# A change to a kernel

A Trainium2 kernel in raw Bass. Each change is traced through the code before it is run; then its result is given, and at the end why.

## The inputs

From the reference program:

~~~python
D_MODEL = 1024
BATCH = 1
SEQ = 1024
DEPTH = 1
DEC_BATCH = 1
DEC_SEQ = 32
PAST_LEN = 1024
CHUNK = 64
Q_BLOCK = 128
HEAD_DIM = 64
FOX_HEADS = 8
DSA_HEADS = 8
DSA_KV_HEADS = 2
IDX_HEADS = 4
IDX_DIM = 64
IDX_TOPK_MAX = 256
ROPE_THETA = 500000.0
ROT_DIM = HEAD_DIM // 4
FOX_WIDTH = FOX_HEADS * HEAD_DIM
DSA_WIDTH = DSA_HEADS * HEAD_DIM
DSA_KV_WIDTH = DSA_KV_HEADS * HEAD_DIM
MIX_WIDTH = FOX_WIDTH + DSA_WIDTH
D_FF = -(-8 * D_MODEL // (3 * 256)) * 256
ALPHA = (2 * DEPTH) ** 0.25
BETA = (8 * DEPTH) ** -0.25
LN_EPS = 1e-5
FORGET_BIAS_INIT = 3.0
IN_SIZES = (FOX_WIDTH, FOX_WIDTH, FOX_WIDTH, FOX_HEADS,
            DSA_WIDTH, DSA_KV_WIDTH, DSA_KV_WIDTH, IDX_HEADS * IDX_DIM, IDX_DIM, IDX_HEADS)
IN_WIDTH = sum(IN_SIZES)
IN_VALUE_PARTS = (2, 6)
kernel_name = "fox_dsa_hybrid_stream_step"
_drawn_inputs = setup_inputs
def setup_inputs(seed: int = 0) -> dict:
    key = jax.random.key(seed)
    ks = jax.random.split(key, 20)
    f32 = jnp.float32
    n = lambda k, s: jax.random.normal(k, s, f32)
    x_prompt = n(ks[0], (BATCH, SEQ, D_MODEL))
    x_sample = n(ks[1], (DEC_BATCH, DEC_SEQ, D_MODEL))
    cache_fox_k = n(ks[2], (DEPTH, DEC_BATCH, PAST_LEN, FOX_HEADS, HEAD_DIM))
    cache_fox_v = n(ks[3], (DEPTH, DEC_BATCH, PAST_LEN, FOX_HEADS, HEAD_DIM)) * BETA
    cache_fox_logf = jax.nn.log_sigmoid(FORGET_BIAS_INIT + n(ks[4], (DEPTH, DEC_BATCH, PAST_LEN, FOX_HEADS)))
    cache_dsa_k = n(ks[5], (DEPTH, DEC_BATCH, PAST_LEN, DSA_KV_HEADS, HEAD_DIM))
    cache_dsa_v = n(ks[6], (DEPTH, DEC_BATCH, PAST_LEN, DSA_KV_HEADS, HEAD_DIM)) * BETA
    cache_idx_k = n(ks[7], (DEPTH, DEC_BATCH, PAST_LEN, IDX_DIM))
    col_scale = jnp.concatenate([jnp.full((sz,), BETA if i in IN_VALUE_PARTS else 1.0, f32)
                                 for i, sz in enumerate(IN_SIZES)])
    w_in = n(ks[8], (DEPTH, D_MODEL, IN_WIDTH)) * D_MODEL ** -0.5 * col_scale
    b_forget = FORGET_BIAS_INIT + 0.5 * n(ks[9], (DEPTH, FOX_HEADS))
    w_out = n(ks[10], (DEPTH, MIX_WIDTH, D_MODEL)) * MIX_WIDTH ** -0.5 * BETA
    ln1_g = 1.0 + 0.05 * n(ks[11], (DEPTH, D_MODEL))
    ln1_b = 0.02 * n(ks[12], (DEPTH, D_MODEL))
    w_gate = n(ks[13], (DEPTH, D_MODEL, D_FF)) * D_MODEL ** -0.5
    w_up = n(ks[14], (DEPTH, D_MODEL, D_FF)) * D_MODEL ** -0.5 * BETA
    w_down = n(ks[15], (DEPTH, D_FF, D_MODEL)) * D_FF ** -0.5 * BETA
    ln2_g = 1.0 + 0.05 * n(ks[16], (DEPTH, D_MODEL))
    ln2_b = 0.02 * n(ks[17], (DEPTH, D_MODEL))
    return {"x_prompt": x_prompt, "x_sample": x_sample,
            "cache_fox_k": cache_fox_k, "cache_fox_v": cache_fox_v, "cache_fox_logf": cache_fox_logf,
            "cache_dsa_k": cache_dsa_k, "cache_dsa_v": cache_dsa_v, "cache_idx_k": cache_idx_k,
            "w_in": w_in, "b_forget": b_forget, "w_out": w_out, "ln1_g": ln1_g, "ln1_b": ln1_b,
            "w_gate": w_gate, "w_up": w_up, "w_down": w_down, "ln2_g": ln2_g, "ln2_b": ln2_b}
def setup_inputs(seed=0):
    import zlib
    import numpy as np
    out = dict(_drawn_inputs(seed))
    spreads = {}
    factors = {'cache_fox_k': 2.694,
     'cache_fox_logf': 8.0,
     'cache_dsa_k': 3.407,
     'cache_idx_k': 3.069,
     'ln1_b': 2.841,
     'ln2_b': 2.88}
    for name, (base, spread) in spreads.items():
        noise = np.random.default_rng([zlib.crc32(name.encode()), seed]).standard_normal(out[name].shape)
        drawn = base * np.exp(spread * noise) if base else spread * noise
        out[name] = __import__('jax').numpy.asarray(drawn.astype(out[name].dtype))
    for name, factor in factors.items():
        out[name] = (out[name] * factor).astype(out[name].dtype)
    return out
~~~

## The kernel

This version passes the check below. Parts that the changes do not touch are left out, as marked.

~~~python
import concourse.bass as bass
from concourse import mybir
F32 = mybir.dt.float32
F32R = mybir.dt.float32r
# ... lines 5 to 10 stand in the diff
ACT = mybir.ActivationFunctionType
P = 128
D = 1024
KD = D // P
SEQ, NEW, PAST = 1024, 32, 1024
ROWS = SEQ + NEW
NT = SEQ // P
TILES = [(t, t * P, P) for t in range(NT)] + [(NT, SEQ, NEW)]
KEYS_S = PAST + NEW
HD = 64
FOX_H, DSA_H, KV_H, IDX_H = 8, 8, 2, 4
ROT = HD // 4
HALF = ROT // 2
CHUNK = 64
TOPK = 256
D_FF = -(-8 * D // (3 * 256)) * 256
ALPHA = 2.0 ** 0.25
LN_EPS = 1e-5
SCALE = HD ** -0.5
BIG = 1e30
LOWEST = -3e38
C_FQ, C_FK, C_FV = 0, 512, 1024
C_FF = 1536
C_DQ = C_FF + FOX_H
C_DK = C_DQ + DSA_H * HD
C_DV = C_DK + KV_H * HD
C_IQ = C_DV + KV_H * HD
C_IK = C_IQ + IDX_H * HD
C_IW = C_IK + HD
IN_WIDTH = C_IW + IDX_H
TC = ROWS // 3
NCH = 3
SEG = []
_at = 0
for _t in range(TOPK // P, NT):
    SEG.append((_t, _at, P, (_t + 1) * P))
    _at += (_t + 1) * P
SEG.append((NT, _at, NEW, KEYS_S))
SCORES = _at + KEYS_S
NSEG = len(SEG)
ON_DVE = [(3, 2), (4, 0)]
ON_ACT = [(6,), (5, 1)]
COL = {j: i for i, j in enumerate(j for part in range(2) for j in ON_DVE[part] + ON_ACT[part])}
SETS = [slice(0, 3), slice(3, NSEG)]
ACT_COLS = [slice(2, 3), slice(5, 7)]
N_ACT = sum(len(x) for x in ON_ACT)
BITS = 16
def f32(ap):
    return ap.bitcast(F32)
class Places:
    def __init__(self, nc, start, end):
        self.nc, self.at, self.end = nc, start, end
    def __call__(self, name, shape, dt):
        n = 2 if dt in (BF16, FP16) else 4
        for s in shape[1:]:
            n *= s
        t = self.nc.alloc_sbuf_tensor_at(name, shape, dt, offset=self.at)
# ... lines 68 to 114 left out
GROUPS = [("ix", [(C_IQ, IX + IDX_H), (C_FF, FOX_H)], False),
# ... lines 116 to 121 left out
FK = [g[0] for g in GROUPS].index("fk")
# ... lines 123 to 143 left out
    for part in (lower, upper):
        sp.dma_start(f32(k_hi[part, cols]), f32(c["kT_hi"][lower, c_, cols])).then_inc(c["stacked_even"], 16)
        sp.dma_start(f32(k_lo[part, cols]), f32(c["kT_lo"][lower, c_, cols])).then_inc(c["stacked_even"], 16)
def stack_odd(sp, c, c_):
    lower, upper, cols = slice(0, HD), slice(HD, P), slice(0, SEQ)
    for to, of in (("qT_hi", "qT_lo"), ("kT_hi", "kT_hi"), ("kT_lo", "kT_lo")):
        sp.dma_start(f32(c[to][lower, c_, cols]), f32(c[of][upper, c_, cols])).then_inc(c["stacked_odd"], 16)
def project(nc, d, c):
    from contextlib import ExitStack
    with ExitStack() as ctx:
        def sem(name):
            return ctx.enter_context(nc.semaphore(name))
        tr, rest, end = c["t_region"], c["rest"], c["end"]
        pl = Places(nc, rest, end)
        x_hi = pl("x_hi", [P, KD, ROWS], F32R)
        x_lo = pl("x_lo", [P, KD, ROWS], F32R)
        first = Places(nc, pl.at, pl.at + 4 * KD * 256)
        w_hi = [pl(f"w_hi{s}", [P, KD, 256], F32R) for s in range(2)]
        second = Places(nc, pl.at, pl.at + 4 * KD * 256)
        w_lo = [pl(f"w_lo{s}", [P, KD, 256], F32R) for s in range(2)]
        third = Places(nc, pl.at, pl.at + 4 * KD * 256)
        w_raw = pl("w_raw", [P, KD, 256], F32)
        c["stack0"] = [first("stack0_q", [P, SEQ], F32R), first("stack0_k_hi", [P, SEQ], F32R),
                       second("stack0_k_lo", [P, SEQ], F32R)]
        ones = Places(nc, second.at, second.end)("ones", [FOX_H, SEQ], F32)
        c["key_bias0"] = second("key_bias0", [P, SEQ], F32)
        negc = third("negc", [FOX_H, SEQ], F32)
        lf_past = c["lf_past"] = third("lf_past", [FOX_H, PAST], F32)
        half = tr + (rest - tr) // 2
        a = Places(nc, tr, half)
        x_raw = a("x_raw", [P, KD, ROWS], F32)
        a = Places(nc, tr, half)
        ix_row = a("ix_row", [P, NT + 1, IX + HD], F32)
        relu = [a(f"relu{s}", [P, KEYS_S], F32) for s in range(2)]
        past_ik = a("past_ik", [P, PAST], F32)
        b = Places(nc, half, rest)
        iT_hi = b("iT_hi", [P, 3, ROWS], F32R)
        iT_lo = b("iT_lo", [P, 3, ROWS], F32R)
        iT_new = b("iT_new", [P, 3, NEW], F32)
        above_buf = Places(nc, half, rest)("above_top", [P, KEYS_S], F32)
        b = Places(nc, half, rest)
        w0_raw = b("w0_raw", [P, KD, width(0)], F32)
        w0_hi = b("w0_hi", [P, KD, width(0)], F32R)
        w0_lo = b("w0_lo", [P, KD, width(0)], F32R)
        stage = [pl(f"stage{s}", [P, TC], F32) for s in range(NSTAGE)]
        iwff = pl("iwff", [P, NT + 1, IDX_H + FOX_H], F32)
        zf = pl("zf", [P, NT + 1, FOX_H], F32)
        az = pl("az", [P, NT + 1, FOX_H], F32)
        lz = pl("lz", [P, NT + 1, FOX_H], F32)
        bf = pl("b_forget_rows", [P, FOX_H], F32)
        cos = pl("cos", [P, NT + 1, HALF], F32)
        sin = pl("sin", [P, NT + 1, HALF], F32)
        ra = pl("rope_a", [P, IDX_H + 1, HALF], F32)
        rb = pl("rope_b", [P, IDX_H + 1, HALF], F32)
        rc = pl("rope_c", [P, IDX_H + 1, HALF], F32)
# ... lines 199 to 220 stand in the diff
        unit_done, unit_out = sem("unit_done"), sem("unit_out")
        roped = sem("roped")
        t_lo_done = sem("t_lo_done")
        stage_free = [sem(f"stage_free{s}") for s in range(NSTAGE)]
        small_loaded, past_loaded = sem("small_loaded"), sem("past_loaded")
        consts, rope_step = sem("consts"), sem("rope_step")
        i_tr, i_hi, i_lo, i_new = sem("i_tr"), sem("i_hi"), sem("i_lo"), sem("i_new")
        i_qk, i_relu, i_sum = sem("i_qk"), sem("i_relu"), sem("i_sum")
        z_done, l_done, logf_done = sem("z_done"), sem("l_done"), sem("logf_done")
        step = sem("step")
        key_done, planes_done = sem("key_done"), sem("planes_done")
        aim = [sem("aim_x"), sem("aim_y")]
        act_counted, top_set, above_done = sem("act_counted"), sem("top_set"), sem("above_done")
        rest_done, low_set, side_done = sem("rest_done"), sem("low_set"), sem("side_done")
        bank_step = sem("rows_out")
        ranked, lfT_done = sem("ranked"), sem("lfT_done")
        c_done, bias_stored = c["c_done"], c["bias_stored"]
        block = ctx.enter_context(nc.Block())
        x_rows = d["xT"].rearrange("(k p) n -> k p n", p=P)
        w_cols = d["w_in"].rearrange("(k p) n -> p k n", p=P)
        def weights(g):
            return (w0_raw, w0_hi, w0_lo) if g == 0 else (w_raw, w_hi[g % 2], w_lo[g % 2])
        def hi_plane(j):
            _, at, rows, L = SEG[j]
            return score[0:rows, at:at + L].bitcast(I16)[:, 0:L]
        def lo_plane(j):
            _, at, rows, L = SEG[j]
            return score[0:rows, at:at + L].bitcast(U16)[:, L:2 * L]
        def key(j):
            _, at, rows, L = SEG[j]
            return score[0:rows, at:at + L]
        def above(j):
            buf = key_buf[:, :].bitcast(F32) if MASKED.index(j) % 2 else above_buf[:, :]
            return buf[0:SEG[j][2], 0:SEG[j][3]]
        def side(j):
            _, at, rows, L = SEG[j]
            return score[0:rows, at:at + L].bitcast(BF16)[:, 0:L]
        def flags(i, j):
            at = i * KEYS_S
            return key_buf[0:SEG[j][2], :].bitcast(BF16)[:, at:at + SEG[j][3]]
        def ranks(j):
            if j % 2 and j > 1 or j == NSEG - 1:
                return w_raw[0:SEG[j][2], :, :].rearrange("p k n -> p (k n)")[:, 0:SEG[j][3]]
# ... lines 264 to 270 stand in the diff
            return (0, 2, 3, 4, 1)[(u - AFTER[0]) % 5]
        def bank(u, rows, n):
            b = bank_number(u)
            return pj[0:rows, b, 0:n] if b < 2 else pi[0:rows, 512 * (b + 1):512 * (b + 1) + n]
        def before_in_bank(u):
            return max((v for v in range(u) if bank_number(v) == bank_number(u)), default=None)
        def loads_of(g):
            return 16 * sum(len(GROUPS[i][1]) for i in range(1, g + 1))
        def stage_value(i):
            return sum({"dkv": 32, "fq": 0}.get(GROUPS[UNITS[STAGED[j]][0]][0], 16)
                       for j in range(i % NSTAGE, i + 1, NSTAGE))
        def aims(p, r):
            return p * (BITS + 1) + r + 1
        def counts_by(p, r, part):
            return (p * BITS + r) * N_ACT + (len(ON_ACT[0]) if part == 0 else N_ACT)
        MASKED = ON_ACT[0] + ON_ACT[1] + ON_DVE[0] + ON_DVE[1]
        def ready_in_slot(u):
            k = u - AFTER[0]
            rows = sum(not GROUPS[UNITS[v][0]][2] for v in AFTER)
            return (4 * min(k, rows) + 5 * max(0, k - rows) + 4) // 3
        IDX = [(j, h) for j in range(NSEG) for h in range(IDX_H)]
        last = OF_GROUP[1][IX_GAP]
        BEFORE, BETWEEN = range(last), last
        PIECES = range(len(IDX) // PARTS * PARTS)
        FILLERS = range(last + 1, last + 1 + len(IDX) // PARTS)
        AFTER = range(FILLERS[-1] + 1, len(UNITS))
        @block.sync
        def _(sp):
            def load_w(g):
                if g >= 2:
                    sp.wait_ge(w_hi_done, g)
                    sp.wait_ge(w_lo_done, g)
                at = 0
                for c0, n in GROUPS[g][1]:
                    sp.dma_start(weights(g)[0][:, :, at:at + n], w_cols[:, :, c0:c0 + n])\
                        .then_inc(w_loaded, 16)
                    at += n
            (c0, n0), (c1, n1) = GROUPS[0][1]
            sp.dma_start(w0_raw[:, :, n0:n0 + n1], w_cols[:, :, c1:c1 + n1]).then_inc(w0_loaded, 16)
            for k in range(KD):
                sp.dma_start(w0_raw[:, k, 0:n0], w_cols[:, k, c0:c0 + n0]).then_inc(x_loaded[k], 16)
                sp.dma_start(x_raw[:, k, :], x_rows[k]).then_inc(x_loaded[k], 16)
            sp.dma_start(cos[:, :, :], d["cos"]).then_inc(small_loaded, 16)
            sp.dma_start(sin[:, :, :], d["sin"]).then_inc(small_loaded, 16)
            sp.dma_start(bf[:, :], d["b_forget"].partition_broadcast(P)).then_inc(small_loaded, 16)
            load_w(1)
            sp.wait_ge(x_lo_done, KD)
            for r in range(2):
                sp.dma_start(past_ik[r * HD:(r + 1) * HD, :], d["past_ikT"]).then_inc(past_loaded, 16)
            n_out = 0
            for g in range(NG):
                name = GROUPS[g][0]
                if g + 2 < NG:
                    load_w(g + 2)
                for u in OF_GROUP[g]:
                    _, t, ch = UNITS[u]
                    if GROUPS[g][2]:
                        s = STAGED.index(u) % NSTAGE
# ... lines 329 to 335 left out
                    if u in ROPED:
                        sp.wait_ge(roped, ROPED.index(u) + 1)
# ... lines 338 to 344 left out
                    i = STAGED.index(u)
# ... lines 346 to 349 left out
                    else:
                        c0 = GROUPS[g][1][0][0] - (C_DQ if name == "dq" else C_FV)
                        sp.dma_start(d[name][r0:r0 + rows, c0:c0 + 256], s[0:rows, 0:256])\
                            .then_inc(stage_free[i % NSTAGE], 16)
                if g == NG - 2:
                    sp.wait_ge(t_lo_done, TRANS.index(OF_GROUP[g][-1]) + 1)
# ... lines 356 to 377 left out
        def _(act):
# ... lines 379 to 385 left out
            def copy_out(u):
# ... lines 387 to 389 left out
                if u in STAGED:
                    i = STAGED.index(u)
                    if i >= NSTAGE:
                        act.wait_ge(stage_free[i % NSTAGE], stage_value(i - NSTAGE))
                        if STAGED[i - NSTAGE] in TRANS:
                            act.wait_ge(t_lo_done, TRANS.index(STAGED[i - NSTAGE]) + 1)
# ... lines 396 to 411 left out
                else:
                    dst, n = stage[i % NSTAGE][0:rows, 0:256], 256
                nc.scalar.copy(dst, bank(u, rows, n)).then_inc(unit_out, 1)
            def index_hi():
                for t, r0, rows in TILES:
                    act.wait_ge(i_tr, t + 1)
                    src = pi[:, (t % 6) * 512:(t % 6) * 512 + 3 * P].rearrange("p (a r) -> p a r", a=3)
                    nc.scalar.copy(iT_hi[:, :, r0:r0 + rows], src[:, :, 0:rows]).then_inc(i_hi, 1)
            def planes(j):
                rows, L = SEG[j][2:]
                act.wait_ge(key_done, j + 1)
                halves = key_buf[0:rows, 0:L]
                nc.scalar.copy(hi_plane(j), halves.bitcast(I16)[:, 1:2 * L:2])
                nc.scalar.copy(lo_plane(j), halves.bitcast(U16)[:, 0:2 * L:2]).then_inc(planes_done, 1)
            def index_relu():
                act.wait_ge(z_done, 1)
                nc.scalar.activation(az[:, :, :], az[:, :, :], ACT.Exp, scale=-1.0).then_inc(l_done, 1)
                act.wait_ge(l_done, 1)
                nc.scalar.activation(lz[:, :, :], az[:, :, :], ACT.Ln, bias=1.0).then_inc(l_done, 1)
                for n, (j, h) in enumerate(IDX):
                    _, _, rows, L = SEG[j]
                    act.wait_ge(i_qk, n + 1)
                    if n >= 2:
                        act.wait_ge(i_sum, n - 1)
                    o = 1536 * (n % 2)
                    nc.scalar.activation(relu[n % 2][0:rows, 0:L], pi[0:rows, o:o + L], ACT.Relu)\
                        .then_inc(i_relu, 1)
                    if n in PIECES[PARTS - 1::PARTS]:
                        take(FILLERS[n // PARTS])
                    if h == 1 and j >= 1:
                        planes(j - 1)
                planes(NSEG - 1)
            act.wait_ge(w0_loaded, 16)
            for k in range(KD):
                act.wait_ge(x_loaded[k], loaded_at[k] + 32)
                last = nc.scalar.copy(w0_hi[:, k, :], w0_raw[:, k, :])
                if k == KD - 1:
                    last.then_inc(w_hi_done, 1)
                nc.scalar.copy(x_hi[:, k, :], x_raw[:, k, :]).then_inc(x_hi_done, 1)
            split_w(1)
            act.wait_ge(x_lo_done, KD)
            def take(u):
                g = UNITS[u][0]
                if u == OF_GROUP[g][0] and 1 <= g < NG - 1:
                    split_w(g + 1)
                copy_out(u)
            for u in BEFORE:
                take(u)
            index_hi()
            take(BETWEEN)
            index_relu()
            left, counts = list(AFTER), [0]
            def evacuate(k):
                while left and ready_in_slot(left[0]) <= k:
                    take(left.pop(0))
# ... lines 467 to 473 stand in the diff
                counts[0] += 1
            act.wait_ge(i_relu, len(IDX))
            act.wait_ge(planes_done, NSEG)
            for p, plane in enumerate((hi_plane, key)):
                for r in range(BITS):
                    for part in range(2):
# ... lines 480 to 486 stand in the diff
                    act.wait_ge(top_set, 1)
                    for i, j in enumerate(MASKED):
                        if i >= 2:
                            act.wait_ge(rest_done, i - 1)
                        col = slice(COL[j], COL[j] + 1)
                        nc.scalar.activation(above(j), hi_plane(j), ACT.Identity, scale=65536.0,
                                             bias=top_value[0:SEG[j][2], col]).then_inc(above_done, 1)
                        if i in (2, 5):
                            evacuate(2 * BITS + i // 4)
            act.wait_ge(low_set, 2)
            for j in range(NSEG):
                rows = SEG[j][2]
                nc.scalar.activation(side(j), key(j), ACT.Sign, scale=-1.0, bias=low[0:rows, COL[j]:COL[j] + 1],
                                     accum_out=sides[0:rows, j:j + 1]).then_inc(side_done, 1)
                evacuate((2 * BITS + 1) * 2 + j // 2)
            for u in left:
                take(u)
        @block.gpsimd
        def _(pool):
            ident16, causal16, corner = c["ident16"], c["causal16"], c["corner"]
            nc.gpsimd.memset(ident[:, :], 0.0).then_inc(rope_step, 1)
            nc.gpsimd.memset(causal16[:, :], 0.0).then_inc(rope_step, 1)
            pool.wait_ge(rope_step, 2)
            nc.gpsimd.affine_select(out=ident[:, :], in_=ident[:, :], compare_op=ALU.not_equal, fill=1.0,
                                    base=0, pattern=[[-1, P]], channel_multiplier=1).then_inc(consts, 1)
            nc.gpsimd.affine_select(out=causal16[:, :], in_=causal16[:, :], compare_op=ALU.is_ge, fill=-BIG,
                                    base=0, pattern=[[-1, P]], channel_multiplier=1).then_inc(consts, 1)
            pool.wait_ge(consts, 2)
            nc.gpsimd.tensor_copy(ident16[:, :], ident[:, :]).then_inc(consts, 1)
            nc.gpsimd.memset(corner[:, :], 0.0).then_inc(rope_step, 1)
            nc.gpsimd.memset(iwff[:, :, :], 0.0).then_inc(consts, 1)
            pool.wait_ge(rope_step, 3)
            nc.gpsimd.memset(corner[0:CHUNK, 2 * P - CHUNK:2 * P], -BIG).then_inc(consts, 1)
            steps = [3]
            def split_w(g):
                n = width(g)
                pool.wait_ge(w_hi_done, g + 1)
                raw, hi, lo = weights(g)
                nc.gpsimd.tensor_tensor(lo[:, :, 0:n], raw[:, :, 0:n], f32(hi[:, :, 0:n]), ALU.subtract)\
                    .then_inc(w_lo_done, 1)
            def rope(view, t, rows, heads):
                x1, x2 = view[:, :, 0:HALF], view[:, :, HALF:ROT]
                co = cos[0:rows, t, :].unsqueeze(1).broadcast_to((rows, heads, HALF))
                si = sin[0:rows, t, :].unsqueeze(1).broadcast_to((rows, heads, HALF))
                for out, x, y in ((ra, x1, co), (rb, x2, si), (rc, x2, co), (rd, x1, si)):
                    nc.gpsimd.tensor_tensor(out[0:rows, 0:heads, :], x, y, ALU.mult).then_inc(rope_step, 1)
                steps[0] += 4
                pool.wait_ge(rope_step, steps[0])
                nc.gpsimd.tensor_tensor(x1, ra[0:rows, 0:heads, :], rb[0:rows, 0:heads, :], ALU.subtract)\
                    .then_inc(rope_step, 1)
                steps[0] += 1
                return nc.gpsimd.tensor_tensor(x2, rc[0:rows, 0:heads, :], rd[0:rows, 0:heads, :], ALU.add)
            split_w(1)
            pool.wait_ge(small_loaded, 48)
            for g in range(NG):
# ... lines 542 to 544 left out
                for u in OF_GROUP[g]:
                    _, t, ch = UNITS[u]
                    if GROUPS[g][2]:
# ... lines 548 to 550 left out
                        nc.gpsimd.tensor_tensor(lo[:, m, ch * TC:(ch + 1) * TC], stage[STAGED.index(u) % NSTAGE][:, :],
# ... lines 552 to 560 left out
                    elif name == "dq":
                        view = stage[STAGED.index(u) % NSTAGE][0:rows, 0:256].rearrange("p (h e) -> p h e", e=HD)
                        heads = 4
                    else:
                        view = stage[STAGED.index(u) % NSTAGE][0:rows, 0:P].rearrange("p (h e) -> p h e", e=HD)
# ... lines 566 to 574 left out
                    pool.wait_ge(roped, ROPED.index(u) + 1)
# ... lines 576 to 578 left out
        def _(pe):
# ... lines 580 to 607 left out
            def index_transposes():
                pe.wait_ge(consts, 5)
                for t, r0, rows in TILES:
# ... lines 611 to 614 left out
                    for a_ in range(3):
                        mm = nc.tensor.transpose(pi[:, o + a_ * P:o + a_ * P + rows],
                                                 ix_row[0:rows, t, a_ * P:(a_ + 1) * P], ident[0:rows, 0:rows])
                    mm.then_inc(i_tr, 1)
            def index_scores():
# ... lines 620 to 622 left out
                for n, (j, h) in enumerate(IDX):
                    t, _, rows, L = SEG[j]
# ... lines 625 to 628 left out
                    if t < NT:
                        qs = slice(t * P, t * P + P)
                        for k0 in range(0, L, 512):
                            ks = slice(k0, min(L, k0 + 512))
                            out = pi[:, o + ks.start:o + ks.stop]
# ... lines 634 to 636 left out
                    else:
                        for k0 in range(0, PAST, 512):
                            nc.tensor.matmul(pi[0:NEW, o + k0:o + k0 + 512], iT_new[part, q, :],
                                             past_ik[part, k0:k0 + 512], start=True, stop=True)
                        mm = nc.tensor.matmul(pi[0:NEW, o + PAST:o + KEYS_S], iT_new[part, q, :],
# ... lines 642 to 657 left out
            for t, r0, rows in TILES:
                mm = nc.tensor.transpose(pi[0:FOX_H, r0:r0 + rows], c["logf"][0:rows, t, :], ident[0:rows, 0:rows])
# ... lines 660 to 664 left out
        def _(dve):
            def key_of(j):
                t, at, rows, L = SEG[j]
                bits, k = score[0:rows, at:at + L].bitcast(I32), key_buf[0:rows, 0:L]
# ... lines 669 to 671 left out
                settled()
                nc.vector.tensor_tensor(k, k, bits, ALU.bitwise_xor).then_inc(key_done, 1)
            n = [0]
            def did(ins):
                n[0] += 1
                ins.then_inc(step, 1)
            def settled():
                dve.wait_ge(step, n[0])
            for k in range(KD):
                dve.wait_ge(x_hi_done, k + 1)
                last = nc.vector.tensor_tensor(w0_lo[:, k, :], w0_raw[:, k, :], f32(w0_hi[:, k, :]), ALU.subtract)
                if k == KD - 1:
                    last.then_inc(w_lo_done, 1)
                nc.vector.tensor_tensor(x_lo[:, k, :], x_raw[:, k, :], f32(x_hi[:, k, :]), ALU.subtract)\
                    .then_inc(x_lo_done, 1)
            dve.wait_ge(consts, 2)
            for j in range(4):
                did(nc.vector.tensor_copy(c["causal_s16"][j * NEW:(j + 1) * NEW, :], c["causal16"][0:NEW, 0:NEW]))
            dve.wait_ge(small_loaded, 48)
            dve.wait_ge(unit_out, OF_GROUP[0][-1] + 1)
            did(nc.vector.tensor_tensor(zf[:, :, :], iwff[:, :, IDX_H:IDX_H + FOX_H],
                                        bf[:, :].unsqueeze(1).broadcast_to((P, NT + 1, FOX_H)), ALU.add))
            settled()
            nc.vector.scalar_tensor_tensor(az[:, :, :], zf[:, :, :], -1.0, zf[:, :, :], ALU.mult, ALU.max)\
                .then_inc(z_done, 1)
            for t, r0, rows in TILES:
                dve.wait_ge(i_hi, t + 1)
                src = pi[:, (t % 6) * 512:(t % 6) * 512 + 3 * P].rearrange("p (a r) -> p a r", a=3)
                nc.vector.tensor_tensor(iT_lo[:, :, r0:r0 + rows], src[:, :, 0:rows],
                                        f32(iT_hi[:, :, r0:r0 + rows]), ALU.subtract).then_inc(i_lo, 1)
            dve.wait_ge(i_lo, NT + 1)
            nc.vector.tensor_tensor(iT_new[:, :, :], f32(iT_hi[:, :, SEQ:ROWS]), f32(iT_lo[:, :, SEQ:ROWS]),
                                    ALU.add).then_inc(i_new, 1)
            dve.wait_ge(l_done, 2)
            nc.vector.scalar_tensor_tensor(c["logf"][:, :, :], zf[:, :, :], 0.0, lz[:, :, :], ALU.min,
                                           ALU.subtract).then_inc(logf_done, 1)
            for i, (j, h) in enumerate(IDX):
                t, at, rows, L = SEG[j]
                dve.wait_ge(i_relu, i + 1)
                w = iwff[0:rows, t, h:h + 1]
                out, r = score[0:rows, at:at + L], relu[i % 2][0:rows, 0:L]
                if h == 0:
                    nc.vector.tensor_scalar(out, r, w, 0.0, ALU.mult, ALU.add).then_inc(i_sum, 1)
                    continue
                dve.wait_ge(i_sum, i)
                nc.vector.scalar_tensor_tensor(out, r, w, out, ALU.mult, ALU.add).then_inc(i_sum, 1)
                if h == IDX_H - 1:
                    dve.wait_ge(i_sum, i + 1)
                    if t < NT:
                        did(nc.vector.memset(score[0:CHUNK, at + L - CHUNK:at + L], LOWEST))
                        settled()
                    key_of(j)
            def one(j, x):
                return x[0:SEG[j][2], COL[j]:COL[j] + 1]
            counted = []
# ... lines 727 to 733 stand in the diff
            def reach(p, r, part, last):
                cols = SETS[part]
                dve.wait_ge(act_counted, counts_by(p, r, part))
                dve.wait_ge(step, last)
                did(nc.vector.tensor_tensor(reached[:, cols], cnt[:, cols], allowed[:, cols], ALU.is_le))
            def lower(p, r, part):
                cols, b = SETS[part], 2.0 ** (BITS - 1 - r)
                dve.wait_ge(aim[part], aims(p, r))
                did(nc.vector.tensor_scalar(lowered[:, cols], candidate[:, cols], b / 2 if r < BITS - 1 else 1.0, None,
                                            ALU.subtract))
            def move(p, r, part):
                cols, b = SETS[part], 2.0 ** (BITS - 1 - r)
                dve.wait_ge(step, n[0])
                nc.vector.scalar_tensor_tensor(candidate[:, cols], reached[:, cols], b, lowered[:, cols], ALU.mult,
                                               ALU.add).then_inc(aim[part], 1)
            def search(p, plane):
                for r in range(BITS):
                    dve.wait_ge(aim[0], aims(p, r))
                    count(ALU.is_lt, plane, ON_DVE[0][0], candidate)
                    if r >= 1:
                        reach(p, r - 1, 1, counted[-2])
                        lower(p, r - 1, 1)
                        move(p, r - 1, 1)
                    count(ALU.is_lt, plane, ON_DVE[0][1], candidate)
                    dve.wait_ge(aim[1], aims(p, r))
                    count(ALU.is_lt, plane, ON_DVE[1][0], candidate)
                    reach(p, r, 0, counted[-2])
                    lower(p, r, 0)
                    move(p, r, 0)
                    count(ALU.is_lt, plane, ON_DVE[1][1], candidate)
                reach(p, BITS - 1, 1, counted[-1])
                lower(p, BITS - 1, 1)
                move(p, BITS - 1, 1)
                for part in range(2):
                    cols = SETS[part]
                    dve.wait_ge(aim[part], aims(p, BITS))
                    if p == 0:
                        did(nc.vector.tensor_tensor(top_key[:, cols], candidate[:, cols], offset[:, cols], ALU.add))
                    else:
                        nc.vector.tensor_tensor(low[:, cols], candidate[:, cols], offset[:, cols], ALU.add)\
                            .then_inc(low_set, 1)
            def aim_first(lowest):
                for part in range(2):
                    cols, acts = SETS[part], ACT_COLS[part]
                    did(nc.vector.memset(candidate[:, cols], lowest + 2.0 ** (BITS - 1)))
                settled()
                for part in range(2):
                    nc.vector.memset(candidate[:, ACT_COLS[part]], lowest + 2.0 ** (BITS - 1) - 0.5).then_inc(aim[part], 1)
            did(nc.vector.memset(cnt[:, :], 0.0))
            did(nc.vector.memset(sides[:, :], 0.0))
            for j in range(NSEG):
                did(nc.vector.memset(konst[:, j:j + 1], TOPK - SEG[j][3] / 2))
            did(nc.vector.memset(offset[:, :], 0.0))
            settled()
            for part in range(2):
                did(nc.vector.memset(offset[:, ACT_COLS[part]], 0.5))
            for j in range(NSEG):
                on_act = j in ON_ACT[0] + ON_ACT[1]
                did(nc.vector.memset(allowed[:, COL[j]:COL[j] + 1], float(SEG[j][3] - (2 if on_act else 1) * TOPK)))
            aim_first(-2.0 ** 15)
            settled()
            dve.wait_ge(planes_done, NSEG)
# ... lines 796 to 799 left out
            for i, j in enumerate(MASKED):
                dve.wait_ge(above_done, i + 1)
                nc.vector.tensor_tensor(key(j), above(j), lo_plane(j), ALU.add).then_inc(rest_done, 1)
            dve.wait_ge(rest_done, NSEG)
# ... lines 804 to 807 left out
            for j0 in range(0, NSEG, 2):
                pair = range(j0, min(NSEG, j0 + 2))
                last = pair[-1]
                dve.wait_ge(side_done, last + 1)
                did(nc.vector.scalar_tensor_tensor(most[:, j0:last + 1], sides[:, j0:last + 1], 0.5,
                                                   konst[:, j0:last + 1], ALU.mult, ALU.add))
                for s in range(5):
                    for i, j in enumerate(pair):
                        rows, L = SEG[j][2:]
                        e, r, w = flags(j % 2, j), ranks(j), want[0:rows, j:j + 1]
# ... lines 818 to 823 left out
                        if s == 1:
                            if j == 3:
                                dve.wait_ge(w_lo_done, NG)
                            did(nc.vector.tensor_tensor_scan(r, e, e, 0.0, ALU.add, ALU.bypass))
                        elif s == 2:
                            did(nc.vector.scalar_tensor_tensor(w, r[:, L - 1:L], 0.5, most[0:rows, j:j + 1], ALU.mult,
                                                               ALU.add))
                        elif s == 3:
                            did(nc.vector.scalar_tensor_tensor(e, r, w, side(j), ALU.is_le, ALU.subtract))
                        elif j < NSEG - 2:
# ... lines 834 to 840 left out
            nc.vector.tensor_tensor_scan(negc[:, :], ones[:, :], pi[0:FOX_H, 0:SEQ], 0.0, ALU.mult, ALU.subtract)\
                .then_inc(c_done, 1)
            nc.vector.tensor_tensor_scan(bias_new[:, :], ones[:, 0:NEW], pi[0:FOX_H, SEQ:ROWS], 0.0, ALU.mult,
# ... lines 844 to 866 left out
        self.batch, self.part, self.at = batch, part, at
# ... lines 868 to 886 left out
        self.step, self.weighted, self.logits, self.joined = None, [], [], []
# ... lines 888 to 907 left out
    before = list(reversed(batches[0].items))
# ... lines 909 to 913 left out
        it.after = [o for o in items[:n] if o.sample or it.sample or o.small == it.small][-1:]
# ... lines 915 to 945 left out
        after = batches[batch.b + 2]
# ... lines 947 to 963 left out
def attention(nc, ctx, pl, exps, scales, c, tag, batches, parts_of_steps, ahead, source, loads, pe_first, act_first, dve_first, logits, bias,
# ... lines 965 to 969 left out
    steps, slots, before, items = plan(batches, parts_of_steps, ahead)
# ... lines 971 to 1001 left out
        at = 1024 if it.small else 0
# ... lines 1003 to 1032 left out
    def _(pe):
# ... lines 1034 to 1058 left out
        def weighted(x):
# ... lines 1060 to 1067 left out
            for y in () if x.sample else x.pieces:
                batch = y.batch
                opening = x is batch.first and y.part == min(z.part for z in x.pieces if z.batch is batch)
                if opening and batch.b in opens:
                    pe.wait_ge(v_lo_done, groups.index(batch.group) + 1)
# ... lines 1073 to 1155 left out
    def _(pool):
        scaled = [0]
        def values(g):
            i = groups.index(g)
# ... lines 1160 to 1168 left out
        for batch in batches:
            if batch.sample:
                continue
            i = groups.index(batch.group)
# ... lines 1173 to 1188 left out
    def _(dve):
# ... lines 1190 to 1195 left out
        def biased_max(it):
# ... lines 1197 to 1200 left out
            one = slice(it.n % 16, it.n % 16 + 1)
            nc.vector.tensor_tensor_reduce(exps_of(it), logits_at(it), in1, -1.0, 3.3e38, ALU.add, ALU.min,
                                           nmax[:, one]).then_inc(freed, 1)
        def finish(batch):
# ... lines 1205 to 1209 left out
            for j in range(4):
                rows, c0 = slice(j * NEW, (j + 1) * NEW), j * HD if sample_cols > HD else 0
                last = nc.vector.tensor_scalar(out_sample(batch.items[0], j), sums(batch)[rows, c0:c0 + HD],
# ... lines 1213 to 1218 left out
        for slot in slots:
            for batch in slot.joined:
                if batch.sample:
                    finish(batch)
                else:
                    dve.wait_ge(tail_done, batch.b + 1)
                    for out, view, _ in places(batch):
                        last = nc.vector.tensor_tensor(out, view(sums(batch)[0:HD, :]), out, ALU.add)
# ... lines 1227 to 1245 left out
def fox(nc, d, c):
    from contextlib import ExitStack
    with ExitStack() as ctx:
        def sem(name):
            return ctx.enter_context(nc.semaphore(name))
        pl = Places(nc, c["after_mix"], c["end"])
# ... lines 1252 to 1262 left out
        pl = Places(nc, k1.at + 4 * KD * 256, c["end"])
# ... lines 1264 to 1267 left out
        def over(name, of, chunk, shape):
            at = c["t_region"] + (4 * ("kT_hi", "kT_lo", "qT_hi", "qT_lo").index(of) + chunk) * ROWS * 4
# ... lines 1270 to 1287 left out
        S = c
# ... lines 1289 to 1372 left out
        def dve_first(dve):
            nc.vector.memset(q_diag[:, :, :], 0.0).then_inc(start_step, 1)
            nc.vector.memset(bias_s[:, PAST - 1:PAST], 0.0)
            nc.vector.tensor_tensor(kT_new[:, :, :], f32(kT_hi[:, :, SEQ:ROWS]), f32(kT_lo[:, :, SEQ:ROWS]), ALU.add)\
                .then_inc(c_done, 1)
            dve.wait_ge(start_step, 1)
            for a in range(4):
                for r in range(2):
                    part = slice(r * HD, (r + 1) * HD)
                    col = ((2 * a + r) % 4) * NEW
                    last = nc.vector.tensor_tensor(q_diag[part, a, col:col + NEW], f32(qT_hi[part, a, SEQ:ROWS]),
                                                   f32(qT_lo[part, a, SEQ:ROWS]), ALU.add)
            last.then_inc(diag_done, 1)
            dve.wait_ge(lf_loaded, 16)
            nc.vector.tensor_tensor_scan(bias_s[:, 0:PAST - 1][:, ::-1], lf_past[:, 1:PAST][:, ::-1],
                                         lf_past[:, 1:PAST][:, ::-1], 0.0, ALU.add, ALU.bypass).then_inc(c_done, 1)
# ... lines 1389 to 1454 left out
        _, r0, rows = TILES[t]
        sp.dma_start(c["q_row"][0:rows, t, :], d["dq"][r0:r0 + rows, :]).then_inc(c["loaded"][t], 16)
def dsa(nc, d, c):
    from contextlib import ExitStack
    with ExitStack() as ctx:
# ... lines 1460 to 1476 left out
        pl = Places(nc, c["after_k_row"], c["end"])
# ... lines 1478 to 1491 left out
        S = c
        def loads(sp, b):
# ... lines 1494 to 1505 left out
            at = SEG[-1][1]
# ... lines 1507 to 1596 left out
        def lower_q(dve, n):
# ... lines 1598 to 1601 left out
            else:
                dve.wait_ge(q_hi, n + (n < Q_ORDER.index(NT)))
# ... lines 1604 to 1620 left out
        def dve_between(dve, i):
            for n in Q_GROUPS[i]:
                lower_q(dve, n)
            if i == 1:
                dve.wait_ge(k_lo, NT // 2 + 1)
                nc.vector.tensor_tensor(kT_new[:, :, :], f32(kT_hi[:, 0:2, SEQ:ROWS]), f32(kT_lo[:, 0:2, SEQ:ROWS]), ALU.add)\
                    .then_inc(diag_done, 1)
        def bias(dve, it):
# ... lines 1629 to 1633 left out
            at = SEG[it.tile - TOPK // P][1]
# ... lines 1635 to 1669 left out
        def out_sample(it, j):
            c0 = 512 + (it.head + j) * HD
            return mix_s[0:NEW, c0:c0 + HD]
# ... lines 1673 to 1685 left out
        both = max(b.b for b in batches if not b.sample and b.items[0].tile == MIX_ORDER[0])
# ... lines 1687 to 1721 left out
class Norm:
    def __init__(self, nc, pl, tag, gain, shift, loaded, signals, earlier=None):
# ... lines 1724 to 1729 left out
        self.step, self.var_done, self.rstd_done = self.signals = signals
        self.earlier, self.n = earlier, 0
# ... lines 1732 to 1738 left out
    def moments(self, dve, t, rows, y):
# ... lines 1740 to 1743 left out
        v.tensor_scalar(self.ve[0:rows, t:t + 1], self.mv[0:rows, t, 1:2], LN_EPS, None, ALU.add)\
# ... lines 1745 to 1749 left out
    def gather(self, dve, t):
        dve.wait_ge(self.step, self.step_at())
        self.settled(dve, self.nc.vector.bn_aggr(self.mv[:, t, :], self.stats[:, t, :]))
        self.nc.vector.tensor_scalar(self.ve[:, t:t + 1], self.mv[:, t, 1:2], LN_EPS, None, ALU.add)\
# ... lines 1754 to 1764 left out
    def shifted(self, dve, t, y, cols, n):
        dve.wait_ge(self.rstd_done, self.rstd_at + n + 2)
        return self.nc.vector.scalar_tensor_tensor(y, y, self.rstd[:, t:t + 1], self.shift[:, cols], ALU.mult, ALU.add)
    def scaled(self, dve, t, rows, y, out, n):
# ... lines 1769 to 1773 left out
        return v.scalar_tensor_tensor(out, y, self.rstd[0:rows, t:t + 1], self.shift[0:rows, :], ALU.mult, ALU.add)
# ... lines 1775 to 1777 left out
def mix_out(nc, d, c, sem, pp, t_rows):
    w_hi, w_lo = c["wo_hi"], c["wo_lo"]
    pl = Places(nc, c["after_mix"], c["end"])
# ... lines 1781 to 1788 left out
    pl = Places(nc, c["mT_hi_at"] + 4 * D, c["end"])
# ... lines 1790 to 1798 left out
    py = pp[:, 4:8, :].rearrange("p b n -> p (b n)")
# ... lines 1800 to 1898 left out
    def vector(dve, beside):
        for n, p in enumerate(order_of_places):
            rows, t = TILES[MIX_ORDER[p]][2], MIX_ORDER[p]
            if p == NT:
# ... lines 1903 to 1905 left out
                nc.vector.scalar_tensor_tensor(y, y, ALPHA, ys[0:NEW, :], ALU.mult, ALU.add).then_inc(pre_done, 1)
                dve.wait_ge(pre_done, n + 1)
                dve.wait_ge(s_copied, 2)
                norm.settled(dve, nc.vector.tensor_tensor(y, y, s_lower[:, :], ALU.add))
            else:
# ... lines 1911 to 1917 left out
                nc.vector.scalar_tensor_tensor(y, x_row[p % 2][:, :], ALPHA, py[:, 1024 * (p % 2):1024 * (p % 2) + D],
                                               ALU.mult, ALU.add).then_inc(pre_done, 1)
# ... lines 1920 to 1944 left out
def at_of(m, q):
    return order(m).index(q)
# ... lines 1947 to 1960 left out
def transposed(name, j):
    return TRANSPOSED.index((name, j)) + 1
def copied(name, j, part=None):
    done = 0
    for x in COPIED:
        n = S_HIGHS[x[1]] if x[0] == "S" else [None]
        if x == (name, j):
            return done + (n.index(part) + 1 if part else len(n))
        done += len(n)
def lowered_at(name, j):
    return LOWERED.index((name, j)) + 1
def made(name, j):
    return ROWS_MADE.index((name, j)) + 1
def bank_before(name, j):
    bank, n = BANKS[name, j], TRANSPOSED.index((name, j))
# ... lines 1976 to 1979 left out
    earlier = [u for u in range(D_LOADS[i]) if USES[u][1] % SLOTS == USES[D_LOADS[i]][1] % SLOTS]
    return max(earlier, default=None)
def mix_and_ffn(nc, d, c):
    from contextlib import ExitStack
    with ExitStack() as ctx:
# ... lines 1985 to 2017 left out
        for name, at in (("T1", [gated_at + j * 2 * D for j in range(4)]),
                         ("T2", [c["x_row0_at"], c["x_row0_at"] + 2 * D, c["ln1_gain_at"], c["ln1_gain_at"] + 2 * D])):
# ... lines 2020 to 2036 left out
        at = Places(nc, ring_at, gated_at)
# ... lines 2038 to 2040 left out
        at = Places(nc, gated_at, spare_at)
# ... lines 2042 to 2044 left out
        bank = {"X": 0, "Y": 2, "Z": 4, "V": 6}
# ... lines 2046 to 2096 left out
        def _(sp):
# ... lines 2098 to 2167 left out
            for i in range(RING, NF):
                u = 2 * NF + i
                if u in D_LOADS:
                    load_d(D_LOADS.index(u))
                load_a(NF + i)
                if i in waiting:
                    store_rows(waiting[i], list(waiting).index(i))
# ... lines 2175 to 2183 left out
        def _(pe):
# ... lines 2185 to 2224 left out
            for x in TRANSPOSED[len(EARLY):TRANSPOSED.index(("B11", 3))]:
# ... lines 2226 to 2295 left out
            def ready(u):
                pe.wait_ge(d_lo_done, load_for(u) + 1)
                if USES[u][0] < 2:
                    pe.wait_ge(a_lo_done, A_LOADS.index(u) + 1)
            def rows_of_tile(u, i, b, begin, end, halves=(0, 1)):
                _, dh, dl = places[USES[u][1] % SLOTS]
                s, rows = A_LOADS.index(u) % RING, slice(i * P, (i + 1) * P)
# ... lines 2303 to 2349 left out
        def _(act):
# ... lines 2351 to 2468 left out
            for i in range(RING, NF):
                u = 2 * NF + i
                if u in D_LOADS:
                    split_d(D_LOADS.index(u))
# ... lines 2473 to 2478 left out
        def _(pool):
# ... lines 2480 to 2565 left out
            for n, t in enumerate(LN_ROUND[1]):
                norm.root(pool, t, P, 5 + n)
                if n < 2:
                    pool.wait_ge(times_rstd, n + 1)
                    nc.gpsimd.tensor_tensor(y[:, t, :], y[:, t, :], shift[:, :], ALU.add).then_inc(scaled_done, 1)
        @block.vector
        def _(dve):
            def mix_weights(m, names):
                dve.wait_ge(w_loaded[m % 2], w_at[m % 2] + 16 * (m // 2 + 1))
                for name in names:
                    if m >= 1:
                        dve.wait_ge(w_lo_done, NQ * (m - 1) + at_of(m - 1, Q_OF[name]) + 1)
                    x, z, op = {"S1": ("A21", "A22", ALU.add), "S2": ("S1", "A11", ALU.subtract),
# ... lines 2579 to 2613 left out
            def second_sum(m):
# ... lines 2615 to 2618 left out
                nc.vector.tensor_tensor(two(u2[:, :]), area("Y"), two(p1[:, :]), ALU.add).then_inc(u2_done, 1)
# ... lines 2620 to 2633 left out
            for m in range(NM):
# ... lines 2635 to 2645 left out
                nc.vector.tensor_tensor(two(u3[:, :]), area("Y"), two(p1[:, :]), ALU.add).then_inc(u3_done, 1)
# ... lines 2647 to 2651 left out
                nc.vector.tensor_tensor(two(other[:, :] if up else of_gated("C22")), area("Z"), two(u3[:, :]), ALU.add)\
# ... lines 2653 to 2665 left out
                nc.vector.tensor_tensor(two(other[:, :] if up else of_gated("C12")), area("Z"), two(u2[:, :]), ALU.add)\
                    .then_inc(c12_done, 1)
            def evacuate(t, rows, b):
                for half in range(2):
                    o = y[0:rows, t, 512 * half:512 * half + 512]
                    last = nc.vector.scalar_tensor_tensor(o, o, ALPHA, pp[0:rows, b + half, :], ALU.mult, ALU.add)
# ... lines 2672 to 2713 left out
            nc.vector.tensor_tensor(y[0:NEW, NT, :], y[0:NEW, NT, :], s_lower[:, :], ALU.add).then_inc(s_added, 1)
# ... lines 2715 to 2736 left out
            for i, t in enumerate(LN_ROUND[1]):
                for half in range(2):
                    dve.wait_ge(tile_done, 2 * i + half + 1)
                    o, b = y[:, t, 512 * half:512 * half + 512], (2 * i + 2) % 8 + half
                    nc.vector.scalar_tensor_tensor(o, o, ALPHA, pp[:, b, :], ALU.mult, ALU.add).then_inc(evacuated, 1)
# ... lines 2742 to 2788 left out
~~~

## The check

Each version is built for the chip and then run in the instruction-level simulator with its race detector on. The run must end, and the outputs must be finite and agree with the reference within bounds. A version can fail by a data race, a semaphore race, a deadlock, NaN or inf, wrong values, a read of memory that it has not written, or a refusal by the build. The simulator fills memory that was never written with NaN and refuses most reads of bytes that still belong to an earlier tile. The race detector takes semaphore waits and drains, with what follows from them, as order. Queue order serves between TensorE's matmuls and transposes, except in the row-tile case below; on another engine it does not order a compute instruction's write after an earlier compute instruction's read, whatever the distance. It also counts as data races, when nothing orders them, two engines on one PSUM bank and 32-partition quadrant, reads included; two matmuls from different row tiles of one tiling mode into one bank and quadrant; and two Pool instructions in which different Q7 cores both read or both write the same 16 partitions, the cores being counted from each operand's start partition. A wait on an engine's compute instruction covers its earlier compute instructions. Most reads of SBUF or PSUM bytes last written under another tensor's name are refused, padding included.

## Change 1, to the kernel above

~~~diff
--- before.py
+++ after.py
@@ -5,6 +5,7 @@
 BF16 = mybir.dt.bfloat16
 FP16 = mybir.dt.float16
 I32 = mybir.dt.int32
+I8 = mybir.dt.int8
 I16 = mybir.dt.int16
 U16 = mybir.dt.uint16
 ALU = mybir.AluOpType
@@ -199,22 +200,20 @@
         rd = pl("rope_d", [P, IDX_H + 1, HALF], F32)
         key_buf = pl("key_buf", [P, KEYS_S], I32)
         cnt = pl("cnt", [P, NSEG], F32)
-        allowed = pl("allowed", [P, NSEG], F32)
         want = pl("want", [P, NSEG], F32)
         reached = pl("reached", [P, NSEG], F32)
-        lowered = pl("lowered", [P, NSEG], F32)
         candidate = pl("candidate", [P, NSEG], F32)
         low = pl("low", [P, NSEG], F32)
         sides = pl("sides", [P, NSEG], F32)
         most = pl("most", [P, NSEG], F32)
         konst = pl("konst", [P, NSEG], F32)
-        offset = pl("offset", [P, NSEG], F32)
         top_value = pl("top_value", [P, NSEG], F32)
         top_key = pl("top_key", [P, NSEG], F32)
         bias_new = pl("bias_new", [FOX_H, NEW], F32)
         score, ident = c["score"], c["ident"]
         pj = ctx.enter_context(nc.psum_tensor("pj", [P, 2, 512], F32))
         pi = ctx.enter_context(nc.psum_tensor("pi", [P, 6 * 512], F32))
+        allowed, lowered, offset = (pi[:, c0:c0 + NSEG] for c0 in (1024, 1032, 1040))
         x_loaded, loaded_at = c["loaded"], c["loaded_at"]
         x_hi_done, x_lo_done = sem("x_hi_done"), sem("x_lo_done")
         w0_loaded, w_loaded, w_hi_done, w_lo_done = sem("w0_loaded"), sem("w_loaded"), sem("w_hi_done"), sem("w_lo_done")
@@ -264,7 +263,13 @@
             at = 512 if j == 1 else 0
             return pi[0:SEG[j][2], at:at + SEG[j][3]]
         def junk(j):
-            return pi[0:SEG[j][2], 1024:1536] if SEG[j][3] == 512 else pi[0:SEG[j][2], 0:SEG[j][3]]
+            rows, L = SEG[j][2:]
+            if j == NSEG - 1:
+                return key_buf[0:rows, :].bitcast(I8)[:, 3072:3072 + L]
+            return pi[0:rows, 0:L]
+        def marks(i, j):
+            at = i * 896
+            return key_buf[0:SEG[j][2], :].bitcast(BF16)[:, at:at + SEG[j][3]]
         def bank_number(u):
             if u < AFTER[0]:
                 return u if u < TOGETHER else u % 2
@@ -467,7 +472,7 @@
             def count(plane, j, bias, into):
                 i = counts[0]
                 if i >= 1:
-                    act.wait_ge(act_counted, i - 1 if j == 1 else i)
+                    act.wait_ge(act_counted, i)
                 rows, col = SEG[j][2], slice(COL[j], COL[j] + 1)
                 nc.scalar.activation(junk(j), plane(j), ACT.Sign, scale=-1.0, bias=bias[0:rows, col],
                                      accum_out=into[0:rows, col]).then_inc(act_counted, 1)
@@ -480,7 +485,7 @@
                         act.wait_ge(aim[part], aims(p, r))
                         for j in ON_ACT[part]:
                             if p == 1 and r == 0:
-                                act.wait_ge(rest_done, MASKED.index(j) + 1)
+                                act.wait_ge(rest_done, 6 if j == NSEG - 1 else MASKED.index(j) + 1)
                             count(plane, j, candidate, cnt)
                         evacuate((p * (BITS + 1) + r) * 2 + part)
                 if p == 0:
@@ -727,7 +732,7 @@
             def count(op, plane, j, against, into=cnt):
                 if len(counted) >= 2:
                     dve.wait_ge(step, counted[-2])
-                nc.vector.tensor_scalar(flags(len(counted) % 2, j), plane(j), one(j, against), 0.0, op, ALU.add,
+                nc.vector.tensor_scalar(marks(len(counted) % 2, j), plane(j), one(j, against), 0.0, op, ALU.add,
                                         accum_out=one(j, into)).then_inc(step, 1)
                 n[0] += 1
                 counted.append(n[0])
~~~

### Trace

1. The diff, hunk by hunk.
 - Imports: `I8` is added.
 - Allocation: `allowed`, `lowered`, `offset` leave SBUF and become fp32 views of `pi` at columns 1024, 1032, 1040, seven columns each.
 - `junk(j)`: j=6 goes to `key_buf` as int8 from byte 3072; the others go to `pi[0:rows, 0:L]`. j=1 previously had `pi` columns 1024:1536.
 - `marks(i, j)` is new: `key_buf` as bf16 at element `i * 896`.
 - ACT `count`: the wait is always `act_counted >= i`.
 - ACT search, p=1, r=0: j=6 waits `rest_done >= 6` instead of 1.
 - DVE `count` writes `marks` instead of `flags`.

2. Shapes. `SEG` has j=0..5 with L = 384, 512, 640, 768, 896, 1024 and 128 rows, then j=6 with 32 rows and L=1056. `ON_ACT` is 6, then 5 and 1. `ON_DVE` is 3, 2, then 4, 0. `COL` gives 3:0, 2:1, 6:2, 4:3, 0:4, 5:5, 1:6.

3. The three new PSUM views span columns 1024 to 1046, all in bank 2 of `pi`. Their users in print are DVE only: memsets, `reach`, `lower`, `move`, and the final additions. Is each operand legal? `reach` reads `cnt` (SBUF) and `allowed` (PSUM). `move` reads `reached` (SBUF) and `lowered` (PSUM). The additions read `candidate` (SBUF) and `offset` (PSUM). Each has one PSUM tensor input; the Trainium skill's PSUM page says a second one would be read as zeros, and no printed instruction has two. `lower` and the memsets write fp32, which meets that page's 4-byte rule. Legal.

4. Are the bytes written before being read? `memset(offset[:, :], 0.0)` writes all seven columns on 128 partitions, then the ACT columns follow after `settled()`. The loop over j writes every `allowed` column, since `COL` covers 0..6. `lower` writes `lowered[:, cols]` before `move` reads the same columns, and `move` waits `step >= n[0]`. The `settled()` in and after `aim_first` covers the `offset` and `allowed` memsets before any search. All are written as `pi` and read as `pi`.

5. Is any other engine in bank 2 of `pi` then? Index scores use offset `1536 * (n % 2)`; only j=6 with even n (24 and 26) reaches 1024:1056. The DVE index loop ends with `wait_ge(i_relu, 28)`, and ACT's relu n=26 waited `i_qk` 27, so PE's write and ACT's read are ordered before the first DVE memset there. `AFTER` units use bank numbers 0, 2, 3, 4, 1: `pj` 0 and 1, or `pi` from 1536, 2048, 2560. None is bank 2. Fillers have u below `AFTER[0]`; by then they alternate `u % 2` in `pj` unless below `TOGETHER`, and they are taken inside `index_relu`, before step 4's memsets. The bank is DVE's alone through the search.

6. ACT junk in PSUM: j=5 takes columns 0:1024, exactly banks 0 and 1; j=1 takes bank 0. Previously j=6 would have reached column 1056 and j=1 used bank 2; both have moved. So ACT and DVE do not share a bank. The write-after-write of j=1 over j=5 in bank 0 is now ordered by `act.wait_ge(act_counted, i)`: for count i=2, it waits for two completions. No wait became weaker.

7. The logf transposes write `pi[0:FOX_H, r0:r0 + rows]`, with t=8 in bank 2. Their wait is in lines left out. They start at column 0, where `ranks(0)`, `ranks(2)` and `ranks(4)` live, and those come after `low` has been made from `offset`. Nothing printed allows them earlier.

8. Do `marks` overlap `junk(6)`? The latter is bytes 3072..4128 on rows 0..31; `key_buf` holds 1056*4 = 4224 bytes, so it is in bounds. Each round makes four counts in the order 3, 2, 4, 0, so `len(counted) % 2` gives 0, 1, 0, 1. Slot 0: j=3 ends at byte 1536, j=4 at 1792. Slot 1 starts at 1792: j=2 ends at 1792+1280 = 3072, j=0 at 2560. In slot 1, j=3 or j=4 would cross 3072, but 16 rounds of four give 64 counts, so search 1 starts with the same parity. The touch at 3072 is exclusive. The two slots are also disjoint, and reuse of a slot waits `counted[-2]`.

9. First use of `key_buf`. `planes(6)` reads it on ACT after `key_done` 7; ACT then waits `planes_done >= 7` before any count, and DVE waits the same before its searches. Both the `junk(6)` write and the `marks` writes follow the reads.

10. Between the searches. `MASKED` is 6, 5, 1, 3, 2, 4, 0; odd indices (j=5, 3, 4) put `above` in `key_buf`, ending at bytes 4096, 3072, 3584. ACT's first such write follows `top_set`, raised after search 0, whose `reach` calls waited on ACT's counts and on the last DVE count. Could p=1 `junk(6)` overwrite `above(4)` before DVE reads it? The old wait of 1 would have allowed it. The new `rest_done >= 6` covers index 5, j=4, the last `key_buf` user; indices 1 and 3 come earlier. Can it hang? ACT has already issued all seven `above` activations, and DVE needs only `above_done` for each, so 6 is reachable.

11. DVE's p=1 `marks` follow `wait_ge(rest_done, NSEG)`, so they overwrite no unread `above`. Final `flags` on DVE lie over `junk(6)`; `reach(1, 15, 0)` waits `counts_by` = 31*3+1 = 94, the last j=6 count, and `counted[-1]` covers the last mark.

12. Values: int8 holds Sign's -1, 0, 1; the start may be any byte by the Trainium skill's SBUF alignment rule. `accum_out` stays fp32 in `cnt`, and the activation-tables page says the accumulator adds fp32 results. So the counts do not change.

13. Weighing: no fault was found. The riskiest access is p=1 `junk(6)` in `key_buf`, closed by `act.wait_ge(rest_done, 6 if j == NSEG - 1 ...)` together with the slot parity of step 8. The residual doubt is in unprinted lines touching `offset` or the transposes. The forecast is a pass.

Verdict before the run: it passes the check (chance of passing: 88 in 100).

### Result

The version passed the check. It also gave the right result on a Trainium2 chip.

## Why change 1 passed

A near version failed with a data race:

~~~text
PsumBankConflict: PSUM bank conflict (core 0): DVE READ(pi) and the earlier Activation WRITE(pi) both use PSUM bank 4, partitions 0-31, and nothing orders them: the earlier instruction is Activation instruction #101 and engine DVE is only synchronized with Activation instructions through #99.
Prior Instruction I-550 : ACT Activation wait:S[act_counted]>=3 out=[dt.float32@pi_set:[[3072, 32], [1, 1056]], dt.float32@cnt_104_set+2:[[7, 32], [1, 1]]] in=[dt.int16@score_49_set+8448:[[10560, 32], [1, 1056]], dt.float32@candidate_107_set+2:[[7, 32], [1, 1]], -1, 0] func=ActivationFunctionType.Sign  update:S[act_counted]++1
[cut]
~~~

From that version to this one (the hunks that bear on the fault; 3 others are left out):

~~~diff
--- before.py
+++ after.py
@@ -6,4 +6,5 @@
 FP16 = mybir.dt.float16
 I32 = mybir.dt.int32
+I8 = mybir.dt.int8
 I16 = mybir.dt.int16
 U16 = mybir.dt.uint16
@@ -266,7 +264,11 @@
             return pi[0:SEG[j][2], at:at + SEG[j][3]]
         def junk(j):
-            if SEG[j][3] == 512:
-                return key_buf[0:SEG[j][2], :].bitcast(BF16)[:, 1536:2048]
-            return pi[0:SEG[j][2], 0:SEG[j][3]]
+            rows, L = SEG[j][2:]
+            if j == NSEG - 1:
+                return key_buf[0:rows, :].bitcast(I8)[:, 3072:3072 + L]
+            return pi[0:rows, 0:L]
+        def marks(i, j):
+            at = i * 896
+            return key_buf[0:SEG[j][2], :].bitcast(BF16)[:, at:at + SEG[j][3]]
         def bank_number(u):
             if u < AFTER[0]:
@@ -484,5 +486,5 @@
                         for j in ON_ACT[part]:
                             if p == 1 and r == 0:
-                                act.wait_ge(rest_done, 6 if j == 1 else MASKED.index(j) + 1)
+                                act.wait_ge(rest_done, 6 if j == NSEG - 1 else MASKED.index(j) + 1)
                             count(plane, j, candidate, cnt)
                         evacuate((p * (BITS + 1) + r) * 2 + part)
~~~

The riskiest point was the bank that `allowed`, `lowered` and `offset` now occupy. Columns 1024 to 1046 lie in bank 2 of `pi`. Segment 6 has 1056 keys, so a junk output at `pi[0:rows, 0:L]` would also enter that bank on partitions 0-31 while the Vector engine reads its thresholds there.

The near version did this. Its message prints a ScalarE `Sign` write of `[1, 1056]` to `pi` on 32 partitions, waiting `act_counted>=3`. That is count 3, segment 6 in round 1. The bank it calls 4 is likely the two of `pj` plus bank 2 of `pi`. The Vector read is not named; likely it is `reach` or `move` closing round 0, which waits only for earlier counts.

The line that prevents it is `return key_buf[0:rows, :].bitcast(I8)[:, 3072:3072 + L]`. Segments 5 and 1 stay within columns 0:1024. The move is safe in `key_buf` because `marks` end at byte 3072 and `act.wait_ge(rest_done, 6 if j == NSEG - 1 ...)` holds the write until `above` of segment 4 has been read.

The rule, that two engines may not use one PSUM bank and quadrant unordered, is in the check, the message and the Trainium skill's PSUM page. That page says such a collision raises an error on the chip; the near version there is not run.

The trace in hindsight. The forecast was right. Step 6 decided it: segment 6's junk would reach column 1056, inside the bank of the new views, and it has moved. Steps 8 to 11 close the risks that the move brings into `key_buf`; slot ends 1792, 3072 and 2560 bytes, `rest_done` 6 and `counts_by` 94 all recount.



Step 7 rests on left-out waits before the logf transposes, and "Nothing printed allows them earlier" leaves that open. In step 5, fillers coming "before step 4's memsets" depends on `PARTS`, which is not printed; it does not matter, since no bank number maps to bank 2 of `pi`. Step 10 relies on where `top_set` is raised, also left out. The pass shows no race in the simulated run at these places, and the chip gave the right result.

To carry over. When small operands move into PSUM, list every output and every input of another engine that reaches the same bank and quadrant, taking the longest segment's last columns. When such an output is then moved into a shared buffer, check the bytes and the wait on that buffer's last reader.
